# A change to a kernel

A Trainium2 kernel in raw Bass. Each change is traced through the code before it is run; then its result is given, and at the end why.

## The inputs

From the reference program:

~~~python
D_MODEL = 2048
BATCH = 1
SEQ = 512
DEPTH = 1
GRID_W = 64
ROPE_THETA = 10000.0
Q_BLOCK = 128
RMS_EPS = 1e-6
MLA_HEADS = 8
MLA_Q_RANK = 512
MLA_KV_RANK = 256
MLA_NOPE_DIM = 128
MLA_ROPE_DIM = 64
MLA_V_DIM = 128
GQA_HEADS = 8
GQA_KV_HEADS = 2
GQA_HEAD_DIM = 128
GQA_GROUP = GQA_HEADS // GQA_KV_HEADS
N_EXPERTS = 16
EC_CAPACITY = 2
EXPERT_FF = 1024
IN_WIDTHS = (
    MLA_Q_RANK,
    MLA_KV_RANK,
    MLA_ROPE_DIM,
    GQA_HEADS * GQA_HEAD_DIM,
    GQA_KV_HEADS * GQA_HEAD_DIM,
    GQA_KV_HEADS * GQA_HEAD_DIM,
    D_MODEL,
    D_MODEL,
)
IN_COLS = sum(IN_WIDTHS)
IN_SPLITS = tuple(int(s) for s in np.cumsum(IN_WIDTHS)[:-1])
kernel_name = "hybrid_mla_gqa_axial_ec_moe_encoder"
_drawn_inputs = setup_inputs
def setup_inputs(seed: int = 0) -> dict:
    key = jax.random.key(seed)
    ks = jax.random.split(key, 24)
    f32 = jnp.float32
    L = DEPTH
    def w(k, shape, fan_in):
        return jax.random.normal(k, shape, f32) * (fan_in ** -0.5)
    def gain(k, shape):
        return 1.0 + 0.02 * jax.random.normal(k, shape, f32)
    return {
        "x": jax.random.normal(ks[0], (BATCH, SEQ, D_MODEL), f32),
        "c": jax.random.normal(ks[1], (BATCH, D_MODEL), f32),
        "w_ada": w(ks[2], (L, D_MODEL, 6 * D_MODEL), D_MODEL),
        "b_ada": 0.02 * jax.random.normal(ks[3], (L, 6 * D_MODEL), f32),
        "g_mix": gain(ks[4], (L, D_MODEL)),
        "w_in": w(ks[5], (L, D_MODEL, IN_COLS), D_MODEL),
        "g_cq": gain(ks[6], (L, MLA_Q_RANK)),
        "g_ckv": gain(ks[7], (L, MLA_KV_RANK)),
        "w_uq": w(ks[8], (L, MLA_Q_RANK, MLA_HEADS * (MLA_NOPE_DIM + MLA_ROPE_DIM)), MLA_Q_RANK),
        "w_ukv": w(ks[9], (L, MLA_KV_RANK, MLA_HEADS * (MLA_NOPE_DIM + MLA_V_DIM)), MLA_KV_RANK),
        "g_qn": gain(ks[10], (L, GQA_HEAD_DIM)),
        "g_kn": gain(ks[11], (L, GQA_HEAD_DIM)),
        "w_br_a": w(ks[12], (L, MLA_HEADS * MLA_V_DIM, D_MODEL), MLA_HEADS * MLA_V_DIM),
        "w_br_b": w(ks[13], (L, GQA_HEADS * GQA_HEAD_DIM, D_MODEL), GQA_HEADS * GQA_HEAD_DIM),
        "w_out": w(ks[14], (L, D_MODEL, D_MODEL), D_MODEL),
        "g_ffn": gain(ks[15], (L, D_MODEL)),
        "w_router": w(ks[16], (L, D_MODEL, N_EXPERTS), D_MODEL),
        "w_e_gate": w(ks[17], (L, N_EXPERTS, D_MODEL, EXPERT_FF), D_MODEL),
        "w_e_up": w(ks[18], (L, N_EXPERTS, D_MODEL, EXPERT_FF), D_MODEL),
        "w_e_down": w(ks[19], (L, N_EXPERTS, EXPERT_FF, D_MODEL), EXPERT_FF),
        "g_final": gain(ks[20], (D_MODEL,)),
    }
def setup_inputs(seed=0):
    import zlib
    import numpy as np
    out = dict(_drawn_inputs(seed))
    spreads = {}
    factors = {'g_mix': 6.085,
     'g_cq': 8.0,
     'g_ckv': 8.0,
     'g_qn': 8.0,
     'g_kn': 7.905,
     'g_ffn': 2.917,
     'g_final': 2.875}
    for name, (base, spread) in spreads.items():
        noise = np.random.default_rng([zlib.crc32(name.encode()), seed]).standard_normal(out[name].shape)
        drawn = base * np.exp(spread * noise) if base else spread * noise
        out[name] = __import__('jax').numpy.asarray(drawn.astype(out[name].dtype))
    for name, factor in factors.items():
        out[name] = (out[name] * factor).astype(out[name].dtype)
    return out
~~~

## The kernel

This version passes the check below. Parts that the changes do not touch are left out, as marked.

~~~python
import math
from contextlib import ExitStack
import numpy as np
import concourse.bass as bass
from concourse import mybir
P = 128
D = 2048
S = 512
T = S // P
KD = D // P
QR, KVR, ROPE, DH = 512, 256, 64, 128
HM, HG, KVG = 8, 8, 2
LAT = QR + KVR + ROPE
GQ = (HG + 2 * KVG) * DH
NE, FF = 16, 1024
CAP = 2 * S // NE
W = 512
# ... lines 18 to 22 left out
ADA_BLOCKS = 6 * D // ADA_W
# ... lines 24 to 38 left out
PAIRS = NE // 2
ROWS = 2
KG = KD // ROWS
DJ = ROWS // 2
EC, NSLOT = 6 * KG, 24 // ROWS
USES = EC // NSLOT
C_ID, C_FOLD, C_IOTA, C_QTAB = 0, 128, 192, 256
C_KC, C_KS, C_GC, C_GS, C_END = 768, 896, 1024, 1280, 1536
def shape_constants():
    half = ROPE // 2
    freqs = (np.float32(10000.0) ** (-np.arange(half, dtype=np.float32) / np.float32(half))).astype(np.float32)
# ... lines 50 to 52 left out
    t = np.arange(S)
# ... lines 54 to 60 left out
    k[:, C_QTAB:C_QTAB + S] = np.concatenate([c1.T, c1.T, -s1.T, s1.T])
# ... lines 62 to 68 left out
def encoder_block(nc, x, c, w_ada, b_ada, g_mix, w_in, g_cq, g_ckv, w_uq, w_ukv, g_qn, g_kn,
                  w_br_a, w_br_b, w_out, g_ffn, w_router, w_e_gate, w_e_up, w_e_down, g_final,
                  consts, sig_gates, out):
    F32, F32R = mybir.dt.float32, mybir.dt.float32r
    ALU, ACT, AX = mybir.AluOpType, mybir.ActivationFunctionType, mybir.AxisListType
    ds = bass.ds
    x_v = x[0].rearrange("(t p) d -> p t d", p=P)
    out_v = out[0].rearrange("(t p) d -> p t d", p=P)
    w_ada_v = w_ada[0].rearrange("(k p) n -> p k n", p=P)
    w_in_v = w_in[0].rearrange("(k p) n -> p k n", p=P)
    w_uq_v = w_uq[0].rearrange("(k p) n -> p k n", p=P)
    w_ukv_v = w_ukv[0].rearrange("(k p) n -> p k n", p=P)
    w_bra_v = w_br_a[0].rearrange("(k p) n -> p k n", p=P)
    w_brb_v = w_br_b[0].rearrange("(k p) n -> p k n", p=P)
    w_out_v = w_out[0].rearrange("(k p) n -> p k n", p=P)
    w_router_v = w_router[0].rearrange("(k p j) n -> p k j n", p=P, j=ROWS)
# ... lines 85 to 91 stand in the diff
        KB = 1024
        sizes = {"ring": 48 * KB, "ada": 20 * KB, "A": 64 * KB, "B": 37 * KB, "C": 32 * KB, "small": 6 * KB + 512}
        arena_at = (nc.sbuf_base + 31) // 32 * 32
        ctx.enter_context(nc.sbuf_tensor("arena", [P, sum(sizes.values()) // 4], F32))
        start = arena_at
        base = {}
# ... lines 98 to 101 left out
        def at(region, offset, name, shape, dt=F32):
            size = 4 * math.prod(shape[1:])
            assert offset + size <= sizes[region], (name, offset, size)
            return nc.alloc_sbuf_tensor_at(name, shape, dt, offset=base[region] + offset)
# ... lines 106 to 108 left out
        ada_tile = at("ada", 0, "ada_tile", [P, NADA, ADA_W])
        ada_acc = at("ada", 16 * KB, "ada_acc", [P, ADA_W])
        sil32 = at("ada", 16 * KB, "sil32", [P, KD, 32])
        zeros = at("ada", 18 * KB, "zeros", [P, W])
        sh_tile = at("B", 13 * KB, "sh_tile", [P, 4, ADA_W])
        sh_acc = [at("B", (29 + 4 * i) * KB, f"sh_acc{i}", [P, ADA_W]) for i in range(2)]
        sc_rows = at("B", 0, "sc_rows", [P, W])
        wq = at("ada", 0, "wq", [P, 2, 4, 256])
        wkv = at("ada", 8 * KB, "wkv", [P, 2, 2, 256])
        q_stage = at("ada", 0, "q_stage", [P, T, DH])
        k_stage = at("ada", 2 * KB, "k_stage", [P, T, DH])
        cqT = at("ada", 12 * KB, "cqT", [P, 4, S])
# ... lines 121 to 126 stand in the diff
        shift_row = at("ada", 17 * KB + 512, "shift_row", [P, NE])
        hT_hi = at("A", 0, "hT_hi", [P, KD, S], F32R)
        hT_lo = at("A", 32 * KB, "hT_lo", [P, KD, S], F32R)
        oT_hi = at("A", 0, "oT_hi", [P, KD, S], F32R)
        oT_lo = at("A", 32 * KB, "oT_lo", [P, KD, S], F32R)
        mT_hi = at("A", 0, "mT_hi", [P, KD, S], F32R)
        mT_lo = at("A", 32 * KB, "mT_lo", [P, KD, S], F32R)
        xgT = at("A", 0, "xgT", [P, KD, 2, CAP])
        heT = at("A", 8 * KB, "heT", [P, 8, P])
        sg = at("A", 12 * KB, "sg", [P, 2, W])
        y32 = [at("A", (16 + 2 * i) * KB, f"y32_{i}", [P, W]) for i in range(4)]
# ... lines 138 to 140 left out
        affT = at("A", 0, "affT", [NE, S])
        work = at("A", 2 * KB, "work", [NE, 2, S])
        gt_m = at("A", 6 * KB, "gt_m", [NE, S])
        eq_m = at("A", 8 * KB, "eq_m", [NE, S])
        rank = at("A", 10 * KB, "rank", [NE, S])
        slotT = at("A", 12 * KB, "slotT", [NE, S])
        e_slot = [at("ring", 8 * i * KB, f"e_slot{i}", [P, ROWS, 2 * W]) for i in range(6)]
        e_slot += [at("AB", (29 + 8 * i) * KB, f"e_slot{6 + i}", [P, ROWS, 2 * W]) for i in range(5)]
        e_slot += [at("ada", 12 * KB, "e_slot11", [P, ROWS, 2 * W])]
        res = [at("A", 8 * i * KB, f"res{i}", [P, D]) for i in (0, 1, 6, 7)]
        x_sb = at("B", 0, "x_sb", [P, T, D])
        zc = at("B", 0, "zc", [P, T, LAT])
        zg = at("B", 13 * KB, "zg", [P, T, GQ])
        mT = at("B", 0, "mT", [P, KD, S])
        x1 = at("B", 5 * KB, "x1", [P, T, D])
        probs1 = at("B", 0, "probs1", [P, T, S])
        xT = at("C", 0, "xT", [P, KD, S])
        junk = at("A", 32 * KB, "junk", [P, D])
# ... lines 159 to 162 left out
        sig = at("C", 0, "sig", [P, 4, S])
# ... lines 164 to 174 left out
        probs0 = at("C", 0, "probs0", [P, T, S])
        pT = at("C", 8 * KB, "pT", [P, 2, S])
        qn = at("C", 12 * KB, "qn", [P, S])
        qr = at("C", 14 * KB, "qr", [P, S])
        kn = at("C", 16 * KB, "kn", [P, S])
        v_sb = at("C", 18 * KB, "v_sb", [P, 2, T, DH])
        krT = at("C", 22 * KB, "krT", [P, S])
        ckvT = at("C", 24 * KB, "ckvT", [P, 2, S])
        sg_in = at("C", 0, "sg_in", [P, 2, 4, S])
        m_tmp = at("C", 16 * KB, "m_tmp", [P, S])
        diag0 = at("C", 18 * KB, "diag0", [P, 4, P])
        junk3 = at("C", 20 * KB, "junk3", [P, W])
        xn = at("C", 0, "xn", [P, T, D])
        gf_row = at("C", 0, "gf_row", [P, D])
# ... lines 189 to 196 left out
        qtab = small("qtab", [P, S])
# ... lines 198 to 203 left out
        ssq = small("ssq", [P, 16])
        rstd = small("rstd", [P, 16])
        unused = small("unused", [P, 1])
        ssq2 = small("ssq2", [P, T, 4])
        zssq = small("zssq", [P, 16, T])
        zr = small("zr", [P, 16, T])
        eps_c = small("eps_c", [P, 1])
# ... lines 211 to 221 left out
        bank = [ctx.enter_context(nc.psum_tensor(f"bank{i}", [P, W], F32)) for i in range(8)]
# ... lines 223 to 256 left out
        sq2_seq, shift_done, shift_ready, lgT_ready, lg_done = (
            sem("sq2_seq"), sem("shift_done"), sem("shift_ready"), sem("lgT_ready"), sem("lg_done"))
# ... lines 259 to 262 left out
        e_full = [sem(f"e_full{i}") for i in range(NSLOT)]
        e_used = sem("e_used")
# ... lines 265 to 268 left out
        y32_ready, yhi_ready, ylo_ready = sem("y32_ready"), sem("yhi_ready"), sem("ylo_ready")
        scat_done, scat_added = sem("scat_done"), sem("scat_added")
        gf_in, std3_ready, rstd3_ready, res_ready = sem("gf_in"), sem("std3_ready"), sem("rstd3_ready"), sem("res_ready")
        stored = sem("stored")
# ... lines 273 to 279 left out
        def _(sp):
            def load_chunk(n, c, src):
                sp.wait_ge(lo_ready, n + 1)
                width = src.shape[2]
                sp.dma_start(stage[:, c % NSTAGE, :, 0:width], src).then_inc(stage_full[c % NSTAGE], 16)
# ... lines 285 to 287 left out
            for row, n, src in ((32, 16, c[0]), (0, 16, g_mix[0]), (16, 16, g_ffn[0]), (48, 4, g_cq[0]), (52, 2, g_ckv[0])):
                sp.dma_start(prow[row:row + n, :], src.rearrange("(k p) -> k p", p=P)).then_inc(rows_in, 16)
            sp.dma_start(brow[:, :], b_ada[0].rearrange("(k p) -> k p", p=P)).then_inc(rows_in, 16)
            sp.dma_start(ffn_rows[0:KG, :, :], g_ffn[0].rearrange("(k p j) -> k p j", p=P, j=ROWS)).then_inc(rows_in, 16)
            sp.dma_start(ffn_rows[KG:3 * KG, :, :], b_ada[0, 3 * D:5 * D].rearrange("(k p j) -> k p j", p=P, j=ROWS)).then_inc(rows_in, 16)
# ... lines 293 to 295 left out
            for dst, a, b in ((iota, C_IOTA, C_QTAB), (qtab, C_QTAB, C_KC)):
                sp.dma_start(dst[:, :], consts[:, a:b]).then_inc(consts_in, 16)
# ... lines 298 to 346 left out
            for c8 in range(8):
                load_gqa(24 + c8)
                half, u = c8 // 4, c8 % 4
# ... lines 350 to 353 left out
                sp.dma_start(cor_tile[c8 % NCOR][:, :, :], w_in_v[:, 4 * u:4 * u + 4, HALF * half:HALF * (half + 1)])\
# ... lines 355 to 415 left out
            sp.dma_start(w_rt[:, :, :].rearrange("p (k j) n -> p k j n", j=ROWS), w_router_v).then_inc(wr_in, 16)
            for t in range(T):
                sp.wait_ge(m_lo, min(KD, 4 * t + 7))
                sp.dma_start(x1[:, t, :], x_v[:, t, :]).then_inc(x1_in, 16)
            with sp.Fori(1, 4) as j:
                for c8 in range(8):
                    load_chunk(N_OUT + 8 * j + c8, c8, w_out_v[:, 2 * c8:2 * c8 + 2, ds(W * j, W)])
# ... lines 423 to 431 stand in the diff
                sp.dma_start(dst, src).then_inc(e_full[c % NSLOT], 16)
            for cc in range(NSLOT):
                if cc < 4:
                    sp.wait_ge(lo_ready, N_EXP + 2 * cc + 2)
                elif cc == 4:
                    sp.wait_ge(chunk_used, N_EXP + NSPLIT)
                elif cc == 11:
                    sp.wait_ge(lsub_ready, 1)
                load_expert_chunk(0, cc, False)
            for cc in range(NSLOT, EC):
                sp.wait_ge(e_used, cc - NSLOT + 1)
                load_expert_chunk(0, cc, False)
            with sp.Fori(1, PAIRS - 1) as p:
                for cc in range(EC):
                    sp.wait_ge(e_used, EC * p + cc - NSLOT + 1)
                    load_expert_chunk(p, cc, False)
            for cc in range(EC):
                sp.wait_ge(e_used, EC * (PAIRS - 1) + cc - NSLOT + 1)
                load_expert_chunk(PAIRS - 1, cc, True)
# ... lines 451 to 459 stand in the diff
            pe.sem_inc(chunk_used, NSPLIT)
            pe.wait_ge(rows_in, 16 * 8)
            pe.wait_ge(ident_in, 16)
            nc.tensor.transpose(bank[5][:, 0:54], prow[:, :], ident[0:54, 0:54])
            nc.tensor.transpose(bank[5][:, 64:160], brow[:, :], ident[0:96, 0:96])
            for j in range(ROWS):
                last = nc.tensor.transpose(bank[5][:, 160 + 3 * KG * j:160 + 3 * KG * (j + 1)], ffn_rows[:, :, j], ident[0:3 * KG, 0:3 * KG])
            last.then_inc(cols_done, 1)
            def ada_columns(i, done, count, ada_acc=ada_acc, by_rows=False):
                ada_rows = ada_acc[:, :].rearrange("q (k p j) -> q k p j", p=P, j=ROWS)
                pe.wait_ge(done, count)
                pe.wait_ge(ada_col_ready, i + 1)
                for i in range(8):
                    piece = ada_rows[:, i // ROWS, :, i % ROWS] if by_rows else ada_acc[:, i * P:(i + 1) * P]
                    last = mm(bank[7][:, i:i + 1], piece, ones[:, 0:1], start=True, stop=True)
                last.then_inc(ada_col_done, 1)
            def shift_columns(half):
                ada_columns(half, sh_done, KD * (half + 1), sh_acc[half])
            def later_columns(r, by_rows=False):
                ada_columns(r - 2, ada_done, KD * (r - ADA_FIRST + 1) + NADA, by_rows=by_rows)
            def dense_block(n0, g0, chunks, k0, act_hi, act_lo, weights_stationary, ready=None, ready_from=0, before=None, free_from=None):
                for cc in range(chunks):
# ... lines 482 to 487 left out
                    for b in range(4):
# ... lines 489 to 491 left out
                        for i, (a, w) in enumerate(passes):
                            if b == 0 and i == 2:
                                pe.wait_ge(lo_ready, n0 + cc + 1 + NSTAGE)
                            for kk in range(2):
# ... lines 496 to 498 left out
                                if weights_stationary:
                                    last = mm(bank[b][:, :], w[:, s, kk, b * P:(b + 1) * P], a[:, k, :], start=first, stop=end)
                                else:
                                    last = mm(bank[b][:, :], a[:, k, b * P:(b + 1) * P], w[:, s, kk, :], start=first, stop=end)
                        if b == 3:
                            last.then_inc(chunk_used, 1)
                        elif cc == chunks - 1:
# ... lines 506 to 516 left out
            def scale_unit(q, u):
# ... lines 518 to 520 left out
                for j in range(4):
# ... lines 522 to 524 left out
                    last = mm(bank[7][32 * j:32 * j + 32, :], sil32[:, 4 * u + j, :], tile, start=u == 0, stop=u == 3)
                last.then_inc(sc_used, 2)
            def scale_columns(q):
                pe.wait_ge(sc_rows_ready, q + 1)
                for i in range(4):
                    last = mm(bank[7][:, i:i + 1], sc_rows[:, i * P:(i + 1) * P], ones[:, 0:1], start=True, stop=True)
# ... lines 531 to 576 left out
            def correction(cc):
                half, u = cc // 4, cc % 4
# ... lines 579 to 586 left out
            def correction_rows(cc):
                if cc == 0:
                    pe.wait_ge(cor_rows_ready, 2)
                    for half, b in ((0, 6), (1, 4)):
                        mm(bank[b][:, 0:HALF], ones[:, :], cor_rows[:, half, :], start=True, stop=True).then_inc(cor_done, 1)
# ... lines 592 to 604 left out
            for i in range(7):
                if i >= 4:
                    pe.wait_ge(pro_ready, i - 3)
                for t in range(T):
                    src = kr2[:, t, :] if i == 6 else zc[:, t, i * P:(i + 1) * P]
# ... lines 610 to 631 left out
            def scores_mla(H):
                for qb in range(4):
# ... lines 634 to 637 left out
                    mm(bank[qb][:, :], qn[:, qb * P:(qb + 1) * P], kn[:, :], start=False, stop=True).then_inc(s_done, 1)
            def attend(Hp, b):
                pe.wait_ge(p_ready, Hp + 1)
                def times_v(kt):
# ... lines 642 to 644 left out
                    mm(bank[4][:, :], v_sb[:, b, kt, :], pT[:, kt % 2, :], start=kt == 0, stop=kt == 3).then_inc(pv_done, 1)
# ... lines 646 to 674 left out
            with pe.Fori(0, 2) as n:
                for g in range(4):
# ... lines 677 to 685 left out
                    for qb in range(4):
                        pe.wait_ge(exp_done, 4 * H + qb + 1)
                        mm(bank[qb][:, :], qn[:, qb * P:(qb + 1) * P], kn[:, :], start=True, stop=True).then_inc(s_done, 1)
# ... lines 689 to 693 left out
            def gate_row(q, diag):
                pe.wait_ge(diag_ready, q + 1)
                mm(bank[5][:, :], ones[:, :], diag[:, :, :], start=True, stop=True).then_inc(row_done, 1)
# ... lines 697 to 726 left out
            for k in range(KD):
                last = mm(bank[7][0:NE, 0:1], w_rt[:, k, :], modcol[:, 48 + k:49 + k], start=k == 0, stop=k == KD - 1)
# ... lines 729 to 731 left out
            mm(bank[7][:, 64:64 + NE], shiftT[:, :], ident[0:NE, 0:NE], start=True, stop=True).then_inc(shift_done, 1)
# ... lines 733 to 748 left out
            for q in range(4):
                pe.wait_ge(diag_ready, 5 + q)
                mm(bank[q][:, :], ones[:, :], diag1[q][:, :, :], start=True, stop=True).then_inc(row_done, 1)
# ... lines 752 to 755 left out
            def gather(b, u):
                for i in range(4):
                    for t in range(T):
                        last = mm(bank[b][:, i * P:(i + 1) * P], xn[:, t, (4 * u + i) * P:(4 * u + i + 1) * P],
                                  sel[:, t, :, :], start=t == 0, stop=t == T - 1)
                last.then_inc(gather_done, 1)
            def scatter(p, jd):
                pe.wait_ge(ylo_ready, 4 * p + jd + 1)
                for t in range(T):
                    if jd > 0:
                        pe.wait_ge(scat_added, 16 * p + 4 * (jd - 1) + t + 1)
                    mm(bank[4 + t][:, :], selT[:, t * P:(t + 1) * P], y_hi[jd % 2][:, :], start=True, stop=False)
                    mm(bank[4 + t][:, :], selT[:, t * P:(t + 1) * P], y_lo[jd][:, :], start=False, stop=True)\
                        .then_inc(scat_done, 1)
            def chunks_full(p, c):
                for e in range(2):
                    pe.wait_ge(e_full[(c + e) % NSLOT], 16 * USES * p + 16 * ((c + e) // NSLOT) + 16)
            def up_chunks(p, c, b0, g):
                chunks_full(p, c)
                for j in range(ROWS):
                    k = ROWS * g + j
                    for h in range(2):
                        for e in range(2):
                            last = mm(bank[b0 + h][64 * e:64 * e + 64, :], xgT[:, k, e, :],
                                      e_slot[(c + e) % NSLOT][:, j, h * W:(h + 1) * W], start=k == 0, stop=k == KD - 1)
                last.then_inc(e_used, 2)
            def down_chunks(p, c, g):
                chunks_full(p, c)
                for j in range(DJ):
                    k = DJ * g + j
                    for h in range(4):
                        for e in range(2):
# ... lines 788 to 801 stand in the diff
                    k_end = ROWS * (g + 1)
                    if first:
                        if g == 0:
                            pe.wait_ge(row_ready, 8)
                        if ROWS * g % 4 == 0:
                            pe.wait_ge(xg_ready, ROWS * g // 4 + 1)
                    elif g == 0:
                        pe.wait_ge(y32_ready, 4 * p - 2)
# ... lines 810 to 813 left out
                    if not first and k_end % 4 == 0:
                        scatter(p - 1, k_end // 4 - 1)
                for g in range(KG):
                    if g == 0 and not first:
                        pe.wait_ge(y32_ready, 4 * p)
                    up_chunks(p, 2 * KG + 2 * g, 2, g)
                    if ROWS * (g + 1) == 4:
                        if first:
                            pe.wait_ge(xg_ready, 4)
                        else:
                            pe.wait_ge(scat_added, 16 * p)
# ... lines 825 to 827 left out
                        for t in range(T):
                            last = mm(bank[5][:, 0:2], sel[:, t, :, :], aff[:, t, ds(2 * p, 2)], start=t == 0, stop=t == T - 1)
                        last.then_inc(val_done, 1)
                pe.wait_ge(selT_ready, p + 1)
                pe.wait_ge(val_ready, p + 1)
                if not last_pair:
                    pe.wait_ge(sel_ready, p + 2)
# ... lines 835 to 841 stand in the diff
                    last.then_inc(tr_done, 1)
                if not last_pair:
                    gather(5, 1)
                pe.wait_ge(silu_ready, 2 * p + 2)
                pe.wait_ge(heT_ready, 2 * p + 2)
                if not last_pair:
                    for g in range(KG):
                        down_chunks(p, 4 * KG + 2 * g, g)
                        if DJ * (g + 1) in (4, 6):
                            u = DJ * (g + 1) // 2
# ... lines 852 to 863 stand in the diff
                gather(4 + u, u)
            pe_pair(0, True, False)
# ... lines 866 to 873 stand in the diff
            def hi(n, c, width=W):
                act.wait_ge(stage_full[c % NSTAGE], 2 * (n - c % NSTAGE) + 16)
                act.wait_ge(chunk_used, n + 1)
                A(w_hi[:, c % NSPLIT, :, 0:width], stage[:, c % NSTAGE, :, 0:width], ACT.Copy).then_inc(hi_ready, 1)
            def load_table(function):
                A(unused[:, :], ones[:, 0:1], function)
# ... lines 880 to 888 left out
            for t in range(T):
# ... lines 890 to 892 left out
                A(junk[:, :], x_sb[:, t, :], ACT.Square, accum_out=ssq[:, t:t + 1]).then_inc(act_seq, 1)
                act.wait_ge(act_seq, t + 1)
                A(rstd[:, t:t + 1], ssq[:, t:t + 1], ACT.Sqrt, bias=eps_c[:, :], scale=1.0 / D).then_inc(std_ready, 1)
# ... lines 896 to 898 left out
            def scaled_hi(q):
# ... lines 900 to 903 left out
                for k in range(4 * q, 4 * q + 4):
                    A(hT_hi[:, k, :], xT[:, k, :], ACT.Copy, scale=a1[:, k:k + 1]).then_inc(hT_hi_ready, 1)
            def shifted_hi(k):
                act.wait_ge(ada_col_ready, 2 + k // 8)
                act.wait_ge(hT_lo_ready, k + 1)
                A(xT[:, k, :], xT[:, k, :], ACT.Identity, scale=a1[:, k:k + 1], bias=modcol[:, k:k + 1]).then_inc(h32_ready, 1)
# ... lines 910 to 936 left out
            def latent_squares(col, size, stat, first):
                for t in range(T):
                    act.wait_ge(act_seq, first + t)
                    A(zjunk[:, 0:size], zc[:, t, col:col + size], ACT.Square, accum_out=zssq[:, stat, t:t + 1]).then_inc(act_seq, 1)
            for j in range(3):
# ... lines 942 to 957 left out
                for b in range(4):
                    act.wait_ge(acc_free, G_Z + 8 + 4 * j + b + 5)
                    for i in range(4):
                        act.wait_ge(act_seq, (4, 20, 44)[j] + 4 * b + i)
                        A(zjunk[:, 0:P], zg[:, b, W * j + P * i:W * j + P * (i + 1)], ACT.Square,
                          accum_out=zssq[:, 4 * j + i, b:b + 1]).then_inc(act_seq, 1)
            def gate_block(j, first):
                for cc in range(2, 8):
                    hi(N_GATE + 8 * j + cc, cc)
                    if first and cc == 4:
# ... lines 968 to 970 left out
                        A(zr[:, 13, :], zssq[:, 13, :], ACT.Sqrt, bias=eps_c[:, :], scale=1.0 / KVR).then_inc(zstd_ready, 1)
# ... lines 972 to 990 left out
            def exponentials(H, b, scale):
                for qb in range(4):
                    act.wait_ge(nmax_ready, 4 * H + qb + 1)
                    A(probs[b][:, qb, :], bank[qb][:, :], ACT.Exp, bias=nmax[:, b, 4 + qb:5 + qb], scale=scale,
                      accum_out=rsum[:, b, qb:qb + 1]).then_inc(exp_done, 1)
# ... lines 996 to 1054 left out
            def square_out(j, t):
                act.wait_ge(x1_ready, 4 * j + t + 1)
                if not isinstance(j, int) or j + t > 0:
                    act.wait_ge(sq2_seq, 4 * j + t)
                A(junk3[:, :], x1[:, t, ds(W * j, W)], ACT.Square, accum_out=ssq2[:, t, ds(j, 1)]).then_inc(sq2_seq, 1)
# ... lines 1060 to 1068 left out
            load_table(ACT.Sqrt)
# ... lines 1070 to 1072 left out
            A(rstd[:, 8:12], ssq[:, 4:8], ACT.Sqrt, bias=eps_c[:, :], scale=1.0 / D).then_inc(std2_ready, 1)
            def normalised(t):
                A(xn[:, t, :].rearrange("q (k j p) -> q k j p", j=ROWS, p=P), x1[:, t, :].rearrange("q (k p j) -> q k j p", p=P, j=ROWS),
                  ACT.Copy, scale=rstd[:, 12 + t:13 + t]).then_inc(xn2_ready, 1)
            load_table(ACT.Exp)
# ... lines 1078 to 1086 left out
            def tokens(p, u, b):
                act.wait_ge(gather_done, 4 * p + u + 1)
                for i in range(4):
                    k = 4 * u + i
                    last = A(xgT[:, k, :, :], bank[b][:, i * P:(i + 1) * P].rearrange("p (e c) -> p e c", e=2), ACT.Identity,
                             scale=a1[:, k:k + 1], bias=modcol[:, 48 + k:49 + k])
                last.then_inc(xg_ready, 1)
            def y_round(p, jd):
                act.wait_ge(y32_ready, 4 * p + jd + 1)
# ... lines 1096 to 1106 stand in the diff
                        tokens(0, u, 4 + u)
                else:
                    for jd in range(4):
                        y_round(p - 1, jd)
                act.wait_ge(e_used, EC * p + 2 * KG)
                for j in range(2):
                    A(sg[:, j, :], bank[j][:, :], ACT.Sigmoid).then_inc(sgm_ready, 1)
                act.wait_ge(selT_done, p + 1)
                A(selT[:, :], bank[4][:, :], ACT.Copy).then_inc(selT_ready, 1)
                if not last_pair:
                    tokens(p + 1, 0, 4)
                for j in range(2):
                    act.wait_ge(tr_done, 2 * p + j + 1)
                    A(heT[:, 4 * j:4 * j + 4, :], bank[6 + j][:, :].rearrange("p (f c) -> p f c", f=4), ACT.Copy)\
                        .then_inc(heT_ready, 1)
                if not last_pair:
                    for u in range(1, 4):
                        tokens(p + 1, u, 4 + u % 2)
                if last_pair:
                    for jd in range(2):
                        y_round(p, jd)
            act_pair(0, True, False)
            with act.Fori(1, PAIRS - 1) as p:
                act_pair(p, False, False)
            act_pair(PAIRS - 1, False, True)
# ... lines 1132 to 1142 stand in the diff
            seq = [0]
            def link(ins):
                seq[0] += 1
                ins.then_inc(dve_seq, 1)
                dve.wait_ge(dve_seq, seq[0])
            def lo(n, c, width=W):
# ... lines 1149 to 1164 left out
            V.memset(eps_c[:, :], EPS)
# ... lines 1166 to 1169 left out
            ffn_cols = bank[5][:, 160:160 + 3 * KD].rearrange("p (j s k) -> p s k j", j=ROWS, s=3)
            V.tensor_copy(pcol[:, 16:32].rearrange("p (k j) -> p k j", j=ROWS), ffn_cols[:, 0, :, :]).then_inc(cols_ready, 1)
            V.tensor_copy(bcol[:, 48:80].rearrange("p (s k j) -> p s k j", s=2, j=ROWS), ffn_cols[:, 1:3, :, :]).then_inc(cols_ready, 1)
# ... lines 1173 to 1181 left out
            for t in range(T):
                dve.wait_ge(std_ready, t + 1)
                V.reciprocal(rstd[:, 4 + t:5 + t], rstd[:, t:t + 1]).then_inc(rstd_ready, 1)
                dve.wait_ge(rstd_ready, t + 1)
                V.tensor_scalar(x_sb[:, t, :], x_sb[:, t, :], rstd[:, 4 + t:5 + t], None, ALU.mult).then_inc(xn_ready, 1)
# ... lines 1187 to 1189 left out
            def shift_steps(n):
                for _ in range(n):
                    m = shift_count[0]
                    shift_count[0] += 1
                    half, k = m // KD, m % KD
                    dve.wait_ge(sh_full[m % 4], 16 * (m // 4) + 16)
                    if k == 0:
                        V.tensor_scalar(sh_acc[half][:, :], sh_tile[:, m % 4, :], siluc[:, 0:1], None, ALU.mult).then_inc(sh_done, 1)
                    else:
                        dve.wait_ge(sh_done, m)
                        V.scalar_tensor_tensor(sh_acc[half][:, :], sh_tile[:, m % 4, :], siluc[:, k:k + 1], sh_acc[half][:, :],
                                               ALU.mult, ALU.add).then_inc(sh_done, 1)
            shift_count = [0]
            def ada_step(k, r):
# ... lines 1204 to 1208 left out
                else:
                    dve.wait_ge(ada_done, m + NADA)
                    V.scalar_tensor_tensor(ada_acc[:, :], ada_tile[:, k % NADA, :], siluc[:, k:k + 1], ada_acc[:, :],
                                           ALU.mult, ALU.add).then_inc(ada_done, 1)
            def ada_finish(i, r):
                dve.wait_ge(ada_col_done, i + 2)
                V.tensor_tensor(modcol[:, ds(8 * r, 8)], bank[7][:, 0:8], bcol[:, ds(8 * r, 8)], ALU.add).then_inc(ada_col_ready, 1)
# ... lines 1216 to 1283 left out
            for half in range(2):
                dve.wait_ge(cor_used, 4 * half + 4)
                V.tensor_copy(cor_rows[:, half, :], bank[4 + half][:, 0:HALF]).then_inc(cor_rows_ready, 1)
            def add_correction(half):
                dve.wait_ge(cor_done, half + 1)
                for t in range(T):
                    part = zc[:, t, HALF * half:HALF * (half + 1)]
                    V.tensor_tensor(part, part, bank[(6, 4)[half]][:, 0:HALF], ALU.add).then_inc(cor_added, 1)
# ... lines 1292 to 1298 left out
            def gate_block(j, r):
                for cc in range(8):
                    lo(N_GATE + 1 + 8 * j + cc, cc + 1)
                    if isinstance(j, int) and j == 0 and cc == 4:
                        dve.wait_ge(zstd_ready, 1)
                        V.reciprocal(zr[:, 0:14, :], zr[:, 0:14, :]).then_inc(zr_ready, 1)
# ... lines 1305 to 1315 left out
            for i in range(7):
                dve.wait_ge(pro_done, i + 1)
                src = bank[4 + i % 4][:, :]
# ... lines 1319 to 1329 left out
            def negative_max(H, b, scale):
                for qb in range(4):
                    dve.wait_ge(s_done, 4 * H + qb + 1)
                    V.tensor_reduce(nmax[:, b, qb:qb + 1], bank[qb][:, :], AX.X, ALU.max).then_inc(nmx_seq, 1)
                    dve.wait_ge(nmx_seq, 4 * H + qb + 1)
                    V.tensor_scalar(nmax[:, b, 4 + qb:5 + qb], nmax[:, b, qb:qb + 1], -scale, None, ALU.mult).then_inc(nmax_ready, 1)
# ... lines 1336 to 1339 left out
            def inverse_sums(H, b):
                dve.wait_ge(exp_done, 4 * H + 8)
                V.reciprocal(rsum[:, b, 4:8], rsum[:, b, 0:4]).then_inc(rinv_seq, 1)
# ... lines 1343 to 1380 left out
            def branch_block(j, last_block):
                gate_diag(32 + 4 * j, diag0)
                for half in range(2):
# ... lines 1384 to 1392 left out
                    dve.wait_ge(sg_full[half], 16 * j + 16)
                    for b in range(4):
                        wait_bank(dve, G_BR // 4 + 2 * j + half, b, n0 + 4)
# ... lines 1396 to 1400 left out
                        else:
                            V.tensor_tensor(m_tmp[:, :].unsqueeze(1), prod, gate, ALU.mult).then_inc(acc_free, 1)
                            dve.wait_ge(acc_free, g0 + b + 5)
                            V.tensor_tensor(m_b, m_b, m_tmp[:, :].unsqueeze(1), ALU.add).then_inc(mT_ready, 1)
# ... lines 1405 to 1418 left out
            def add_out(j, n_next):
                for b in range(4):
# ... lines 1421 to 1423 left out
                    V.tensor_tensor(x1[:, b, ds(W * j, W)], x1[:, b, ds(W * j, W)], m_tmp[:, :], ALU.add).then_inc(x1_ready, 1)
# ... lines 1425 to 1440 left out
            link(V.scalar_tensor_tensor(a1[:, :], modcol[:, 64:80], 1.0, pcol[:, 16:32], ALU.add, ALU.mult))
# ... lines 1442 to 1451 left out
            dve.wait_ge(sq2_seq, 16)
            V.tensor_reduce(ssq[:, 4:8], ssq2[:, :, :], AX.X, ALU.add).then_inc(std2_ready, 1)
# ... lines 1454 to 1456 left out
            link(V.reciprocal(rstd[:, 12:16], rstd[:, 8:12]))
# ... lines 1458 to 1462 left out
            link(V.tensor_tensor(slots[:, :, 0:NE], bank[7][:, 0:T * NE].rearrange("p (t e) -> p t e", t=T),
                                 rstd[:, 12:16].unsqueeze(2).broadcast_to([P, T, NE]), ALU.mult))
            link(V.tensor_tensor(slots[:, :, 0:NE], slots[:, :, 0:NE], shift_row[:, :].unsqueeze(1).broadcast_to([P, T, NE]), ALU.add))
            link(V.tensor_reduce(lmx[:, 0:4], slots[:, :, 0:NE], AX.X, ALU.max))
# ... lines 1467 to 1469 left out
            link(V.tensor_reduce(lmx[:, 4:8], aff[:, :, 0:NE], AX.X, ALU.add))
            link(V.reciprocal(lmx[:, 0:4], lmx[:, 4:8]))
# ... lines 1472 to 1474 left out
            link(V.tensor_copy(affT[:, :], bank[4][0:NE, :]))
            src = affT[:, :]
            for i in range(CAP // 8):
                link(V.max(m8[:, :], src))
                if i < CAP // 8 - 1:
                    link(V.match_replace(work[:, i % 2, :], m8[:, :], src, -1.0))
                    src = work[:, i % 2, :]
            link(V.tensor_scalar(gt_m[:, :], affT[:, :], m8[:, 7:8], 0.0, ALU.is_gt, ALU.add, accum_out=cnt[:, 0:1]))
            link(V.tensor_scalar(cnt[:, 1:2], cnt[:, 0:1], -1.0, float(CAP), ALU.mult, ALU.add))
            link(V.tensor_scalar(eq_m[:, :], affT[:, :], m8[:, 7:8], None, ALU.is_equal))
            link(V.tensor_tensor_scan(rank[:, :], eq_m[:, :], eq_m[:, :], 0.0, ALU.add, ALU.bypass))
            link(V.scalar_tensor_tensor(eq_m[:, :], rank[:, :], cnt[:, 1:2], eq_m[:, :], ALU.is_le, ALU.mult))
            link(V.tensor_tensor(gt_m[:, :], gt_m[:, :], eq_m[:, :], ALU.add))
            link(V.tensor_tensor_scan(rank[:, :], gt_m[:, :], gt_m[:, :], 0.0, ALU.add, ALU.bypass))
            link(V.tensor_tensor(rank[:, :], rank[:, :], gt_m[:, :], ALU.mult))
            V.tensor_scalar(slotT[:, :], rank[:, :], -1.0, None, ALU.add).then_inc(slotT_ready, 1)
            V.memset(slots[:, :, NE:NE + 2], -1.0)
            dve.wait_ge(slots_done, 1)
            link(V.tensor_copy(slots[:, :, 0:NE], bank[5][:, 0:T * NE].rearrange("p (t e) -> p t e", t=T)))
# ... lines 1494 to 1497 left out
                last.then_inc(sel_ready, 1)
            def y_scaled(p, jd, chunks):
                dve.wait_ge(e_used, EC * p + chunks)
                V.scalar_tensor_tensor(y32[jd][:, :], bank[jd][:, :], val[:, 0:1], gt_row[:, jd * W:(jd + 1) * W],
                                       ALU.mult, ALU.mult).then_inc(y32_ready, 1)
            def y_rest(p, jd):
# ... lines 1504 to 1514 stand in the diff
                y_rest(p, 0)
                y_rest(p, 1)
                add_scattered(p, 0)
                y_rest(p, 2)
                add_scattered(p, 1)
                y_rest(p, 3)
                add_scattered(p, 2)
                add_scattered(p, 3)
            def dve_pair(p, first, last_pair):
# ... lines 1524 to 1531 left out
                if not last_pair:
                    select(p + 1)
                for j in range(2):
                    dve.wait_ge(e_used, EC * p + 4 * KG)
                    dve.wait_ge(silu_ready, 2 * p + j + 1)
                    V.tensor_tensor(sg[:, j, :], bank[2 + j][:, :], sg[:, j, :], ALU.mult).then_inc(he_ready, 1)
                dve.wait_ge(val_ready, p + 1)
                if last_pair:
                    for jd in range(2):
                        y_scaled(p, jd, 5 * KG)
# ... lines 1542 to 1567 stand in the diff
            seq = [0]
            def link(ins):
                seq[0] += 1
                ins.then_inc(pool_seq, 1)
                pool.wait_ge(pool_seq, seq[0])
            pool.wait_ge(cols_done, 1)
            pool.wait_ge(zr_ready, 1)
            loads = [(rope_kc[:, :, :], consts[:, C_KC:C_KS]), (rope_ks[:, :, :], consts[:, C_KS:C_GC]),
                     (rope_gc[:, :, :, :], consts[:, C_GC:C_GS]), (rope_gs[:, :, :, :], consts[:, C_GS:C_END])]
            for dst, src in loads[:2]:
                pool.dma_start(dst, src.rearrange("p (t f) -> p t f", t=T)).then_inc(tab_in, 16)
            for dst, src in loads[2:]:
                pool.dma_start(dst, src.rearrange("p (t h f) -> p t h f", t=T, h=2)).then_inc(tab_in, 16)
# ... lines 1581 to 1593 left out
            link(G.tensor_tensor(td, kr_2, rope_kc[:, :, :], ALU.mult))
            for o in (0, 64):
                G.tensor_tensor(kr2[:, :, o:o + 32], ta, tb, ALU.subtract)
                ins = G.tensor_tensor(kr2[:, :, o + 32:o + 64], tc_, td, ALU.add)
            link(ins)
            NH = HG + KVG
            for t in range(T):
# ... lines 1601 to 1605 left out
                link(G.tensor_tensor(z4, z4, zr[:, 0:NH, t].unsqueeze(2).broadcast_to([P, NH, DH]), ALU.mult))
                link(G.tensor_tensor(z4, z4, g_row[:, :, :], ALU.mult))
# ... lines 1608 to 1610 left out
                link(G.tensor_tensor(r_d[:, :, :, :], x2_, cos, ALU.mult))
                G.tensor_tensor(x1_, r_a[:, :, :, :], r_b[:, :, :, :], ALU.subtract)
                ins = G.tensor_tensor(x2_, r_c[:, :, :, :], r_d[:, :, :, :], ALU.add)
                if t < T - 1:
                    link(ins)
# ... lines 1616 to 1659 left out
~~~

## The check

Each version is built for the chip and then run in the instruction-level simulator with its race detector on. The run must end, and the outputs must be finite and agree with the reference within bounds. A version can fail by a data race, a semaphore race, a deadlock, NaN or inf, wrong values, a read of memory that it has not written, or a refusal by the build. The simulator fills memory that was never written with NaN and refuses most reads of bytes that still belong to an earlier tile.

## Change 1, to the kernel above

~~~diff
--- before.py
+++ after.py
@@ -85,7 +85,7 @@
     w_gate_v = w_e_gate[0].rearrange("e (k p j) n -> k p e (j n)", p=P, j=ROWS)
     w_up_v = w_e_up[0].rearrange("e (k p j) n -> k p e (j n)", p=P, j=ROWS)
     w_down_v = w_e_down[0].rearrange("e (k p j) n -> k p e (j n)", p=P, j=DJ)
-    w_down_half_v = w_e_down[0].rearrange("e (k p j) n -> k e p j n", p=P, j=ROWS)
+    w_down_last_v = w_e_down[0].rearrange("e (k p j) n -> k e p j n", p=P, j=2 * ROWS)
     sig_v = sig_gates.rearrange("(m p) s -> p m s", p=P)
     ctx = ExitStack()
     with ctx:
@@ -121,6 +121,7 @@
         gt_row = at("ada", 0, "gt_row", [P, D])
         sel = at("ada", 8 * KB, "sel", [P, T, 2, CAP])
         selT = at("ada", 10 * KB, "selT", [P, S], F32R)
+        selT32 = at("ada", 10 * KB, "selT32", [P, S])
         h2T = at("ada", 12 * KB, "h2T", [P, 2, S])
         w_rt = at("ada", 16 * KB, "w_rt", [P, KD, NE])
         shiftT = at("ada", 17 * KB, "shiftT", [NE, P])
@@ -423,9 +424,13 @@
             def load_expert_chunk(p, c, last_pair):
                 stage_of, g, e = c // (2 * KG), c % (2 * KG) // 2, c % 2
                 slot = e_slot[c % NSLOT]
-                if stage_of == 2 and last_pair:
-                    half, m = g // (KG // 2), g % (KG // 2)
-                    dst, src = slot[:, :, :], w_down_half_v[m, 2 * p + e, :, :, half * 2 * W:(half + 1) * 2 * W]
+                if stage_of == 2 and last_pair and g < KG // 2:
+                    rows = slice(g % 2 * ROWS, (g % 2 + 1) * ROWS)
+                    dst, src = slot[:, :, :], w_down_last_v[g // 2, 2 * p + e, :, rows, 0:2 * W]
+                elif stage_of == 2 and last_pair:
+                    jd, u = 2 + (g - KG // 2) // 2, g % 2
+                    dst = slot[:, :, :].rearrange("p j (i n) -> p (j i) n", n=W)
+                    src = w_down_last_v[u, 2 * p + e, :, :, jd * W:(jd + 1) * W]
                 else:
                     src = (w_gate_v, w_up_v, w_down_v)[stage_of][g][:, ds(2 * p + e, 1), :]
                     dst = slot[:, :, :].rearrange("p j n -> p (j n)").unsqueeze(1)
@@ -451,9 +456,11 @@
             sp.wait_ge(xg_ready, 4 * PAIRS)
             sp.dma_start(gf_row[:, :], g_final.partition_broadcast(P)).then_inc(gf_in, 16)
             for t in range(T):
-                sp.wait_ge(res_ready, t + 1)
-                sp.dma_start(out_v[:, t, :], res[t][:, :]).then_inc(stored, 16)
-            sp.wait_ge(stored, 16 * T)
+                for half in range(2):
+                    sp.wait_ge(res_ready, 2 * t + half + 1)
+                    sp.dma_start(out_v[:, t, half * 2 * W:(half + 1) * 2 * W], res[t][:, half * 2 * W:(half + 1) * 2 * W])\
+                        .then_inc(stored, 16)
+            sp.wait_ge(stored, 16 * 2 * T)
         @block.tensor
         def _(pe):
             mm = nc.tensor.matmul
@@ -788,14 +795,22 @@
                             last = mm(bank[h][64 * e:64 * e + 64, :], heT[:, k, 64 * e:64 * e + 64],
                                       e_slot[(c + e) % NSLOT][:, 2 * j + h // 2, h % 2 * W:(h % 2 + 1) * W], start=k == 0, stop=k == 7)
                 last.then_inc(e_used, 2)
-            def down_half_chunks(p, c, half, m):
+            def down_half_chunks(p, c, m):
                 chunks_full(p, c)
                 for j in range(ROWS):
                     k = ROWS * m + j
                     for h in range(2):
                         for e in range(2):
-                            last = mm(bank[2 * half + h][64 * e:64 * e + 64, :], heT[:, k, 64 * e:64 * e + 64],
+                            last = mm(bank[h][64 * e:64 * e + 64, :], heT[:, k, 64 * e:64 * e + 64],
                                       e_slot[(c + e) % NSLOT][:, j, h * W:(h + 1) * W], start=k == 0, stop=k == 7)
+                last.then_inc(e_used, 2)
+            def down_quarter_chunks(p, c, jd, u):
+                chunks_full(p, c)
+                for i in range(2 * ROWS):
+                    k = 2 * ROWS * u + i
+                    for e in range(2):
+                        last = mm(bank[jd][64 * e:64 * e + 64, :], heT[:, k, 64 * e:64 * e + 64],
+                                  e_slot[(c + e) % NSLOT][:, i // 2, i % 2 * W:(i % 2 + 1) * W], start=k == 0, stop=k == 7)
                 last.then_inc(e_used, 2)
             def pe_pair(p, first, last_pair):
                 for g in range(KG):
@@ -835,7 +850,7 @@
                     gather(4, 0)
                 for h in range(2):
                     pe.wait_ge(he_ready, 2 * p + h + 1)
-                    dj = ROWS if last_pair else DJ
+                    dj = 2 * ROWS if last_pair else DJ
                     he_rows = sg[:, h, :].rearrange("q (k p j) -> q k p j", p=P, j=dj)
                     for f in range(4):
                         last = nc.tensor.transpose(bank[6 + h][:, f * P:(f + 1) * P], he_rows[:, f // dj, :, f % dj], ident[:, :])
@@ -852,12 +867,12 @@
                             pe.wait_ge(xg_ready, 4 * p + 3 + u)
                             gather(2 + u, u)
                 else:
-                    for half in range(2):
-                        for m in range(KG // 2):
-                            down_half_chunks(p, 4 * KG + KG * half + 2 * m, half, m)
-                            if half == 1 and ROWS * (m + 1) == 4:
-                                scatter(p, 0)
-                    scatter(p, 1)
+                    for m in range(KG // 2):
+                        down_half_chunks(p, 4 * KG + 2 * m, m)
+                    for i in range(4):
+                        down_quarter_chunks(p, 5 * KG + 2 * i, 2 + i // 2, i % 2)
+                        if i < 3:
+                            scatter(p, i)
             pe.wait_ge(sel_ready, 1)
             pe.wait_ge(xn2_ready, T)
             for u in range(2):
@@ -866,8 +881,10 @@
             with pe.Fori(1, PAIRS - 1) as p:
                 pe_pair(p, False, False)
             pe_pair(PAIRS - 1, False, True)
-            for jd in (2, 3):
-                scatter(PAIRS - 1, jd)
+            pe.wait_ge(y32_ready, 4 * PAIRS)
+            for t in range(T):
+                pe.wait_ge(scat_added, 16 * (PAIRS - 1) + 8 + t + 1)
+                mm(bank[4 + t][:, :], selT32[:, t * P:(t + 1) * P], y32[3][:, :], start=True, stop=True).then_inc(scat_done, 1)
         @block.scalar
         def _(act):
             A = nc.scalar.activation
@@ -1096,11 +1113,16 @@
                 if jd >= 2:
                     act.wait_ge(scat_done, 16 * p + 4 * (jd - 1))
                 A(y_hi[jd % 2][:, :], y32[jd][:, :], ACT.Copy).then_inc(yhi_ready, 1)
+            def final_square(jd, t):
+                act.wait_ge(scat_added, 16 * (PAIRS - 1) + 4 * jd + t + 1)
+                act.wait_ge(sq2_seq, 16 + 4 * jd + t)
+                A(junk3[:, :], x1[:, t, jd * W:(jd + 1) * W], ACT.Square, accum_out=ssq2[:, t, jd:jd + 1]).then_inc(sq2_seq, 1)
             def final_squares(jd):
                 for t in range(T):
-                    act.wait_ge(scat_added, 16 * (PAIRS - 1) + 4 * jd + t + 1)
-                    act.wait_ge(sq2_seq, 16 + 4 * jd + t)
-                    A(junk3[:, :], x1[:, t, jd * W:(jd + 1) * W], ACT.Square, accum_out=ssq2[:, t, jd:jd + 1]).then_inc(sq2_seq, 1)
+                    final_square(jd, t)
+            def final_std(t):
+                act.wait_ge(std3_ready, t + 1)
+                A(ssq[:, 12 + t:13 + t], ssq[:, 8 + t:9 + t], ACT.Sqrt, bias=eps_c[:, :], scale=1.0 / D).then_inc(rstd3_ready, 1)
             def act_pair(p, first, last_pair):
                 if first:
                     for u in range(4):
@@ -1132,11 +1154,13 @@
             final_squares(0)
             y_round(PAIRS - 1, 2)
             final_squares(1)
-            y_round(PAIRS - 1, 3)
+            load_table(ACT.Sqrt)
             final_squares(2)
-            final_squares(3)
-            act.wait_ge(std3_ready, 1)
-            A(ssq[:, 12:16], ssq[:, 8:12], ACT.Sqrt, bias=eps_c[:, :], scale=1.0 / D).then_inc(std3_ready, 1)
+            for t in range(T):
+                final_square(3, t)
+                if t:
+                    final_std(t - 1)
+            final_std(T - 1)
         @block.vector
         def _(dve):
             V = nc.vector
@@ -1504,11 +1528,13 @@
                 dve.wait_ge(yhi_ready, 4 * p + jd + 1)
                 V.tensor_tensor(y_lo[jd][:, :], y32[jd][:, :], y_hi[jd % 2][:, :].bitcast(F32), ALU.subtract)\
                     .then_inc(ylo_ready, 1)
+            def add_scattered_tile(p, jd, t):
+                dve.wait_ge(scat_done, 16 * p + 4 * jd + t + 1)
+                V.tensor_tensor(x1[:, t, jd * W:(jd + 1) * W], x1[:, t, jd * W:(jd + 1) * W], bank[4 + t][:, :],
+                                ALU.add).then_inc(scat_added, 1)
             def add_scattered(p, jd):
                 for t in range(T):
-                    dve.wait_ge(scat_done, 16 * p + 4 * jd + t + 1)
-                    V.tensor_tensor(x1[:, t, jd * W:(jd + 1) * W], x1[:, t, jd * W:(jd + 1) * W], bank[4 + t][:, :],
-                                    ALU.add).then_inc(scat_added, 1)
+                    add_scattered_tile(p, jd, t)
             def y_added(p):
                 for jd in range(4):
                     y_scaled(p, jd, EC)
@@ -1542,26 +1568,38 @@
                     for jd in range(2):
                         y_rest(p, jd)
                     add_scattered(p, 0)
-                    for jd in (2, 3):
-                        y_scaled(p, jd, EC)
+                    y_scaled(p, 2, 5 * KG + KG // 2)
                     y_rest(p, 2)
                     add_scattered(p, 1)
-                    y_rest(p, 3)
                     add_scattered(p, 2)
-                    add_scattered(p, 3)
+                    y_scaled(p, 3, EC)
             select(0)
             dve_pair(0, True, False)
             with dve.Fori(1, PAIRS - 1) as p:
                 dve_pair(p, False, False)
             dve_pair(PAIRS - 1, False, True)
-            dve.wait_ge(sq2_seq, 32)
-            V.tensor_reduce(ssq[:, 8:12], ssq2[:, :, :], AX.X, ALU.add).then_inc(std3_ready, 1)
-            dve.wait_ge(std3_ready, 2)
-            link(V.reciprocal(rstd[:, 0:4], ssq[:, 12:16]))
+            def square_sum(t):
+                dve.wait_ge(sq2_seq, 16 + 12 + t + 1)
+                V.tensor_reduce(ssq[:, 8 + t:9 + t], ssq2[:, t, :], AX.X, ALU.add).then_inc(std3_ready, 1)
+            def results(t):
+                dve.wait_ge(rstd3_ready, t + 1)
+                link(V.reciprocal(rstd[:, t:t + 1], ssq[:, 12 + t:13 + t]))
+                for half in range(2):
+                    cols = slice(half * 2 * W, (half + 1) * 2 * W)
+                    V.scalar_tensor_tensor(res[t][:, cols], x1[:, t, cols], rstd[:, t:t + 1], gf_row[:, cols], ALU.mult, ALU.mult)\
+                        .then_inc(res_ready, 1)
+            add_scattered_tile(PAIRS - 1, 3, 0)
+            add_scattered_tile(PAIRS - 1, 3, 1)
+            square_sum(0)
+            add_scattered_tile(PAIRS - 1, 3, 2)
+            square_sum(1)
+            add_scattered_tile(PAIRS - 1, 3, 3)
             dve.wait_ge(gf_in, 16)
-            for t in range(T):
-                V.scalar_tensor_tensor(res[t][:, :], x1[:, t, :], rstd[:, t:t + 1], gf_row[:, :], ALU.mult, ALU.mult)\
-                    .then_inc(res_ready, 1)
+            results(0)
+            for t in range(1, T):
+                if t < T - 1:
+                    square_sum(t + 1)
+                results(t)
         @block.gpsimd
         def _(pool):
             G = nc.gpsimd
~~~

### Trace

**Step 1, the hunks in order.**
- The last pair's down view takes j=4, so k has 2 values.
- `selT32` is an F32 alias of `selT`, ada 10–12 KB.
- The loader's last-pair stage 2 sends g<4 to half rows of columns 0:1024 and g≥4 to 512-column quarters.
- SP stores halves of `res`, counted by `res_ready` and `stored`.
- PE has `down_half_chunks` on banks 0 and 1, `down_quarter_chunks` on bank `jd`, `dj`=4, and scatters 0–2 placed between quarters. A last fp32 scatter uses `selT32` and `y32[3]` on banks 4–7.
- ACT squares per tile, loads the Sqrt table early, and takes four roots signalled on `rstd3_ready`.
- DVE splits the adds, drops `y_rest(p, 3)`, and sums, inverts and scales per tile.

**Step 2, do weight rows match `heT`?** KG=8, EC=48, NSLOT=12. The view splits 1024 = 2·128·4, so block u, partition p, index j is row 512u+4p+j. For the transposes `he_rows = sg[:, h, :]` with j=4 has one k, and f picks element 4p+f. `heT[:, 4h+f]` is therefore row 512h+4p+f.
Half chunks: m=0 loads `g//2`=0, rows 0:2, for k=0,1. m=1 takes rows 2:4, k=2,3. m=3 takes u=1, rows 2:4, k=6,7. These match.
Quarters: i=0 has c=40, g=4, and both sides have jd=2, u=0. i=1 has c=42, g=5, jd=2, u=1. i=3 has c=46, g=7, jd=3, u=1. k=4u+i gives 0..7.

**Step 3, is the slot layout legal and read back in the same form?** A slot is [P,2,1024]. `"p j (i n) -> p (j i) n"` with n=512 has strides 1024 and 512, which merge to step 512, count 4. Row r sits at `[:, r // 2, r % 2 * W]`, exactly what the quarter matmul reads. The source is [P,4,512], the same shape. Partitions stay in dim 0, as the Trainium skill's DMA page demands. For g<4 both sides are [P,2,1024].

**Step 4, `e_used` in the last pair, p=7.** Up stages leave 336+32. Four half calls add 8, giving 336+40, met by `y_scaled(p, jd, 5 * KG)` for jd 0 and 1. Quarters 0 and 1 give 44 = 5·8+4, the wait of `y_scaled(p, 2, ...)`. Quarters 2 and 3 give 48, the wait for jd=3. The total stays 48, so the loader's `EC*7 + cc - 11` is unchanged; cc=47 needs 36, reached during the half chunks. `chunks_full` still uses slot and use number of the same c.

**Step 5, can PE, DVE and ACT block each other?** After quarter 0, `scatter(7,0)` waits `ylo_ready` 29. DVE has scaled 0 and 1, ACT rounds both inside `act_pair`, and DVE runs `y_rest` 0 and 1. Closed. DVE then adds scatter 0 (`scat_done` 113..116) and waits for `e_used` 44, from quarter 1. That quarter follows `scatter(7,0)` on PE and waits only on weights.
`scatter(7,1)` needs `ylo_ready` 30 and `scat_added` 113..116, both available. ACT squares jd 0, then `y_round(7,2)` waits `y32_ready` 31 and `scat_done` 116. DVE `y_rest(7,2)` gives `ylo_ready` 31, then adds scatter 1. PE does quarter 2 and `scatter(7,2)`, which waits `scat_added` 117..120. DVE adds it, while PE runs quarter 3; `e_used` 48 releases `y_scaled(7,3)` and `y32_ready` 32. No cycle appears.

**Step 6, the final fp32 scatter.** Each matmul waits `scat_added >= 120 + t + 1`, the DVE read of that bank from scatter 2. The `y32_ready` wait of 4·8=32 covers the write of `y32[3]`. Who wrote `selT32`'s bytes? ACT's `A(selT[:, :], bank[4]...)`, and PE passed `pe.wait_ge(selT_ready, p + 1)`. `e_slot11` starts at ada 12 KB, so it does not touch 10–12 KB. Both operands are F32, output is 512 fp32 in one bank, and start=True clears it. `selT` is a transpose of a selection; the gate value is applied through `val` in `y_scaled`. Dropping the hi/lo split therefore leaves the same sum. `scat_done` reaches 125..128, what `add_scattered_tile(7,3,t)` asks.

**Step 7, PSUM conflicts.** Does quarter 0 overwrite bank 2 while DVE still reads it? PE waited `he_ready` 2p+2 before its transposes, and DVE signals that on its bank 2 and 3 reads. Banks 0 and 1 are protected by the `silu_ready` wait. DVE reads bank 0 or 1 while PE writes 2, and bank 2 while PE writes 3 or 4–7. The two experts write partitions 0–63 and 64–127, different quadrants, so each `start` clears only its own bits under the PSUM page's zero-region rule.

**Step 8, tail deadlock.** DVE: tiles (3,0) and (3,1), then `square_sum(0)` waits `sq2_seq` 29. ACT's `final_square(3,0)` needs `scat_added` 125 and `sq2_seq` 28; nothing behind it is needed. DVE adds tile 2; `square_sum(1)` waits 30 from `final_square(3,1)`, which precedes `final_std(0)`. Tile 3 is added before `results(0)`. Then `results(0)` waits `rstd3_ready` 1, whose root needs `std3_ready` 1. Middle trip: `square_sum(2)` waits 31, and `final_std(1)` sits behind `final_square(3,2)`, already releasable. Last: `square_sum(3)` waits 32 before `results(2)`, and `results(3)` waits 4. All close.

**Step 9, same-engine data and semaphores.** The VectorE page warns that DRAIN does not protect a read after write. `results(0)` reads x1 written by DVE adds; `sq2_seq` 29 comes from an ACT square that waited for `scat_added` 125. For tile 3, `sq2_seq` 32 is waited before `results(2)`. The reciprocal goes through `link`. ACT's `ssq[8+t]` read waits on `std3_ready`; the roots write separate columns. `std3_ready` now has only DVE increments and `rstd3_ready` only ACT's in the printed lines. `junk3` reuse is chained by `sq2_seq`.

**Step 10, `res` over live bytes?** `res[0]` and `res[1]` lie on `xgT`, `heT` and `sg`; `res[2]` and `res[3]` at A 48–64 KB lie on expert slots. DVE waited `e_used` 48 in `y_scaled(7,3)`, after PE's last such read. The last scatter reads `y32[3]` at A 22–24 KB and ada, untouched. The placement of `y_hi` and `y_lo` is left out, but their readers finished before `scat_done` 124, already waited.

**Step 11, stores and table.** `res_ready` becomes 2t+half+1, two increments per tile in the same order; eight stores give 128 = 16·2·4, and both halves cover 2048 columns. `gf_in` is waited before any result. The early table load sits before squares only; table choice is made per activation at compile time, so it affects time. Its `unused` write has no printed reader.

**Step 12, weighing.** No fault survives. The riskiest new access is the read of `selT32` and `y32[3]`, closed by `pe.wait_ge(selT_ready, p + 1)` and `pe.wait_ge(y32_ready, 4 * PAIRS)`. Next is the per-tile x1 read, closed by `dve.wait_ge(sq2_seq, 16 + 12 + t + 1)`. The expectation is a pass; residual doubt lies in omitted lines.

Verdict before the run: it passes the check (chance of passing: 90 in 100).

### Result

The version read memory that it had not written, or went out of bounds.

~~~text
RuntimeError: Attempt to read data for sbuf tensor selT32_68 (id: 26) accessed memory that's potentially conflicting with
  - selT_67 (line 105, 
~~~

## Trying a fix

The message, which is cut after `line 105`, refuses a read through `selT32_68` because its bytes conflict with `selT_67`; line 105 is the shared allocation return in `at`. Both tensors lie at ada 10 KB and span 512 four-byte elements. ACT writes them through `A(selT[:, :], bank[4][:, :], ACT.Copy)`, and no printed line writes `selT32`. The first read under that name is the last scatter's `mm(bank[4 + t][:, :], selT32[...], ...)`, so the bytes still belong to `selT`. The wait on `selT_ready` orders the accesses but does not change the owner. The added `selT32` allocation and its use set this off. A repair can read through the tensor that was written, at dtype F32. `bitcast(F32)` does so, as `y_rest` already does for `y_hi`. A copy would need space and a semaphore. No other printed addition reads through an unwritten alias.

~~~diff
--- before.py
+++ after.py
@@ -122,5 +122,4 @@
         sel = at("ada", 8 * KB, "sel", [P, T, 2, CAP])
         selT = at("ada", 10 * KB, "selT", [P, S], F32R)
-        selT32 = at("ada", 10 * KB, "selT32", [P, S])
         h2T = at("ada", 12 * KB, "h2T", [P, 2, S])
         w_rt = at("ada", 16 * KB, "w_rt", [P, KD, NE])
@@ -885,5 +884,5 @@
             for t in range(T):
                 pe.wait_ge(scat_added, 16 * (PAIRS - 1) + 8 + t + 1)
-                mm(bank[4 + t][:, :], selT32[:, t * P:(t + 1) * P], y32[3][:, :], start=True, stop=True).then_inc(scat_done, 1)
+                mm(bank[4 + t][:, :], selT[:, t * P:(t + 1) * P].bitcast(F32), y32[3][:, :], start=True, stop=True).then_inc(scat_done, 1)
         @block.scalar
         def _(act):
~~~

The final scatter now reads `selT`, the tensor ACT wrote, with both operands seen as F32; a cast between equal widths keeps shape and addresses. Removing the alias changes no region total and no semaphore count. The remaining risks are a build refusal of the cast as a stationary operand and a fault in the tail that the stopped run never reached, such as the per-tile squares or half stores. The printed counts close, so a pass is likely. Chance of passing: 89 in 100.

The patched version passed the check.

The run confirms that with the read of `selT` through `bitcast(F32)` and without the alias the version passes, so the check finds no second fault in the tail; the patched version was not run on a chip. The patch only quiets the check: the last scatter reads the same bytes as the same float32 values, under the same waits. It gives up no part of the change and no overlap.

## Why change 1 failed

The deciding rule is the check's: it "refuses most reads of bytes that still belong to an earlier tile", and it judges by the tensor a read goes through, not by address and order. Before the change `scatter` took its selection from `selT` itself, the tensor ScalarE had written, for all four column blocks, so every such read went through the writer's name.

On a chip (not run) this read would likely do no harm: `pe.wait_ge(selT_ready, p + 1)` already orders it after the write, and by the SBUF skill page an operand is only a start address with steps and counts. Only the checker objects.

The trace in hindsight. Step 6 went wrong. It asked "Who wrote `selT32`'s bytes?" and answered with a write under another name. It took the shared address and the `selT_ready` wait as enough. The question it needed was who writes those bytes under the name `selT32` before the first read. Step 12 then ranked this very read among the riskiest and closed it with two semaphore waits, which order the bytes but do not pass ownership.

Step 6 also said that the sum stays the same without the hi/lo split, with no check of precision. The patched version keeps the float32 product and its values agree within bounds, so that was harmless. The recounted numbers hold: `e_used` 40, 44 and 48 past 336, `scat_added` 120 + t + 1, `stored` 128.

To carry over. When a change allocates a second tensor over live bytes to read them, in another dtype or the same, look for a write under the new name before the first read; a semaphore after a write through the old name does not satisfy this simulator, while a bitcast of the writer's tensor does.
